# A change to a kernel

A Trainium2 kernel in Tile for eight cores. Each change is traced through the code before it is run; then its result is given, and at the end why.

## The inputs

From the reference program:

~~~python
D_MODEL = 1024
BATCH = 1
SEQ = 2048
DEPTH = 1
D_MIX = D_MODEL
D_A = D_MIX // 2
D_B = D_MIX - D_A
CHUNK = 128
H_A = 4
HD_A = D_A // H_A
H_B = 4
HD_B = D_B // H_B
CONV_W = 31
D_FF = 4 * D_MODEL
IN_COLS = 2 * D_A + 2 * D_B
EPS = 1e-6
kernel_name = "hybrid_sgu_conformer_conv_block"
_drawn_inputs = setup_float32
def setup_float32(seed: int = 0) -> dict:
    key = jax.random.key(0)
    ks = jax.random.split(key, 20)
    f32 = jnp.float32
    nrm = lambda k, shape, scale: jax.random.normal(k, shape, f32) * scale
    return {
        "x": jax.random.normal(ks[0], (BATCH, SEQ, D_MODEL), f32),
        "norm1_g": 1.0 + nrm(ks[1], (DEPTH, D_MODEL), 0.05),
        "w_in": nrm(ks[2], (DEPTH, D_MODEL, IN_COLS), D_MODEL ** -0.5),
        "sgu_ln_g": 1.0 + nrm(ks[3], (DEPTH, D_A), 0.05),
        "sgu_ln_b": nrm(ks[4], (DEPTH, D_A), 0.02),
        "sgu_w": nrm(ks[5], (DEPTH, H_A, CHUNK, CHUNK), CHUNK ** -0.5),
        "sgu_b": 1.0 + nrm(ks[6], (DEPTH, H_A, CHUNK), 0.1),
        "conv_w": nrm(ks[7], (DEPTH, CONV_W, D_B), CONV_W ** -0.5),
        "conv_b": nrm(ks[8], (DEPTH, D_B), 0.02),
        "conv_ln_g": 1.0 + nrm(ks[9], (DEPTH, D_B), 0.05),
        "conv_ln_b": nrm(ks[10], (DEPTH, D_B), 0.02),
        "w_out": nrm(ks[11], (DEPTH, D_MIX, D_MODEL), D_MIX ** -0.5),
        "norm2_g": 1.0 + nrm(ks[12], (DEPTH, D_MODEL), 0.05),
        "w_ff1": nrm(ks[13], (DEPTH, D_MODEL, D_FF), D_MODEL ** -0.5),
        "w_ff2": nrm(ks[14], (DEPTH, D_FF, D_MODEL), D_FF ** -0.5),
        "final_g": 1.0 + nrm(ks[15], (D_MODEL,), 0.05),
    }
def setup_float32(seed=0):
    import zlib
    import numpy as np
    out = dict(_drawn_inputs(seed))
    spreads = {}
    factors = {'sgu_ln_g': 4.247,
     'sgu_ln_b': 24.792,
     'conv_b': 4.045,
     'conv_ln_b': 7.055,
     'conv_ln_g': 3.636,
     'sgu_b': 2.922}
    for name, (base, spread) in spreads.items():
        noise = np.random.default_rng([zlib.crc32(name.encode()), seed]).standard_normal(out[name].shape)
        drawn = base * np.exp(spread * noise) if base else spread * noise
        out[name] = __import__('jax').numpy.asarray(drawn.astype(out[name].dtype))
    for name, factor in factors.items():
        out[name] = (out[name] * factor).astype(out[name].dtype)
    return out
def setup_inputs():
    return {k: jnp.asarray(v).astype(jnp.bfloat16) for k, v in setup_float32(0).items()}
~~~

## The kernel

This version passes the check below.

~~~python
import numpy as np
from concourse import bass, mybir
from concourse.libnrt import PhysicalAddress, get_dma_mask_from_physical, logical_to_physical_core_id
BF = mybir.dt.bfloat16
F32 = mybir.dt.float32
ACT = mybir.ActivationFunctionType
ALU = mybir.AluOpType
PE = mybir.EngineType.PE
ORDERED = {mybir.EngineType.PE, mybir.EngineType.Activation, mybir.EngineType.DVE}
EPS = 1e-6
TOK = 256
HALO = 32
SPANS = (("A", 0, 128, 1), ("B", 128, 64, 2), ("C", 192, 32, 4), ("D", 224, 32, 4))
NT = TOK + HALO
def input_shard_spec():
    return {}
def kernel(tc, ins, outs):
    nc = tc.nc
    out = outs[0]
    pid = nc.partition_id()
    prev = (pid + 7) % 8
    eye = np.eye(128, dtype=np.float32)
    tabA_np = np.concatenate([eye, np.triu(np.ones((128, 128), dtype=np.float32))], axis=1)
    S_np = np.zeros((128, 4, 128), dtype=np.float32)
    for i in range(4):
        for p in range(128):
            S_np[p, i, :] = -0.5 / 128
            S_np[p, i, 32 * i + p % 32] += 0.5
    I32_np = np.tile(np.eye(32, dtype=np.float32), (4, 1))
    tabB_np = np.concatenate([S_np.reshape(128, 512), I32_np], axis=1)
    pair_np = np.concatenate([np.tile(np.eye(64, dtype=np.float32), (2, 2)), np.tile(np.eye(32, dtype=np.float32), (4, 4))], axis=1) / 1024.0
    mask_np = np.ones((8, 128), dtype=np.float32)
    mask_np[0] = 0.0
    tabA_d = nc.inline_tensor(tabA_np, name="c_tabA")
    tabB_d = nc.inline_tensor(tabB_np, name="c_tabB")
    pair_d = nc.inline_tensor(pair_np, name="c_pair")
    mask_d = nc.inline_tensor(mask_np, name="c_mask")
    xr = ins["x"][0]
    with (
        tc.sbuf_pool(name="const", bufs=1) as cp,
        tc.sbuf_pool(name="w", bufs=11) as wp,
        tc.sbuf_pool(name="act", bufs=1) as ap,
        tc.sbuf_pool(name="tmp", bufs=2) as tp,
        tc.psum_pool(name="ps", bufs=8) as pp,
        tc.manual_schedule(engines=ORDERED),
    ):
        def psum(shape, dtype, name):
            return pp.tile(shape, dtype, name=name, tag="ps")
        xt = ap.tile([128, 2, 1024], BF, name="xt")
        xh = ap.tile([HALO, 1024], BF, name="xh")
        for t in range(2):
            nc.sync.dma_start(out=xt[:, t, :], in_=xr[bass.ds(pid * TOK + t * 128, 128), :])
        nc.sync.dma_start(out=xh[:], in_=xr[bass.ds(prev * TOK + (TOK - HALO), HALO), :])
        tabA = cp.tile([128, 256], BF, name="tabA")
        nc.gpsimd.dma_start(out=tabA[:], in_=tabA_d[:, :])
        ident = tabA[:, 0:128]
        tril = tabA[:, 128:256]
        vecs = ap.tile([32, 128], BF, name="vecs")
        vrow = {"norm1_g": 0, "norm2_g": 8}
        def load_vec(eng, nme, n):
            eng.dma_start(out=vecs[vrow[nme]:vrow[nme] + n, :], in_=ins[nme].rearrange("o (k p) -> (o k) p", p=128))
        load_vec(nc.scalar, "norm1_g", 8)
        cwr = ap.tile([124, 128], BF, name="cwr")
        nc.scalar.dma_start(out=cwr[:], in_=ins["conv_w"].rearrange("o k (c p) -> (o k c) p", p=128))
        load_vec(nc.scalar, "norm2_g", 8)
        hmask = cp.tile([HALO, 1], F32, name="hmask")
        nc.gpsimd.dma_start(out=hmask[:], in_=mask_d[bass.ds(pid, 1), 0:HALO].rearrange("o p -> p o"))
        tabB = cp.tile([128, 544], BF, name="tabB")
        nc.gpsimd.dma_start(out=tabB[:], in_=tabB_d[:, :])
        hvec = ap.tile([16, 128], BF, name="hvec")
        sgw = ap.tile([128, 4, 128], BF, name="sgw")
        sgb = ap.tile([1, 4, 128], BF, name="sgb")
        lng = cp.tile([128, 512], BF, name="lng")
        lnb = cp.tile([128, 512], BF, name="lnb")
        fgB = cp.tile([128, 1024], BF, name="fgB")
        fgq = {"A": fgB, "B": cp.tile([128, 512], BF, name="fg2"), "C": cp.tile([128, 256], BF, name="fg4")}
        fgq["D"] = fgq["C"]
        pairm = cp.tile([128, 256], F32, name="pairm")
        for i, nme in enumerate(("conv_b", "conv_ln_g", "conv_ln_b")):
            nc.gpsimd.dma_start(out=hvec[4 * i:4 * i + 4, :], in_=ins[nme].rearrange("o (k p) -> (o k) p", p=128))
        nc.gpsimd.dma_start(out=sgw[:], in_=ins["sgu_w"].rearrange("o h t s -> t (o h) s"))
        win_r = ins["w_in"].rearrange("o (k p) c -> p (o k) c", p=128)
        W = {}
        for nme in ("gate", "val", "v", "u"):
            W[nme] = wp.tile([128, 8, 512], BF, name="w_" + nme, tag="w")
        for nme, c0, h in (("gate", 1536, 0), ("val", 1024, 0), ("gate", 1536, 1), ("val", 1024, 1), ("v", 512, 0), ("v", 512, 1), ("u", 0, 0), ("u", 0, 1)):
            nc.sync.dma_start(out=W[nme][:, :, h * 256:(h + 1) * 256], in_=win_r[:, :, c0 + h * 256:c0 + (h + 1) * 256])
        wout_r = ins["w_out"].rearrange("o (k p) c -> p (o k) c", p=128)
        wo = []
        for n in range(2):
            wt = wp.tile([128, 8, 512], BF, name=f"wo{n}", tag="w")
            nc.sync.dma_start(out=wt[:], in_=wout_r[:, :, n * 512:(n + 1) * 512])
            wo.append(wt)
        w1_r = ins["w_ff1"].rearrange("o (k p) c -> p (o k) c", p=128)
        w1 = []
        for n in range(8):
            wt = wp.tile([128, 8, 512], BF, name=f"w1_{n}", tag="w")
            nc.sync.dma_start(out=wt[:], in_=w1_r[:, :, n * 512:(n + 1) * 512])
            w1.append(wt)
        w2_r = ins["w_ff2"].rearrange("o (k p) c -> p (o k) c", p=128)
        w2 = []
        for n in range(8):
            wt = wp.tile([128, 4, 1024], BF, name=f"w2_{n}", tag="w")
            nc.sync.dma_start(out=wt[:], in_=w2_r[:, n * 4:(n + 1) * 4, :])
            w2.append(wt)
        V, A, G, T = nc.vector, nc.scalar, nc.gpsimd, nc.tensor
        warm = cp.tile([128, 256], BF, name="warm")
        V.memset(warm[:], 0.0)
        ones1 = cp.tile([1, 128], BF, name="ones1")
        V.memset(ones1[:], 1.0)
        onesb = cp.tile([128, 128], BF, name="onesb")
        V.memset(onesb[:], 1.0)
        onesc = cp.tile([128, 1], BF, name="onesc")
        V.memset(onesc[:], 1.0 / 128)
        mhalf = cp.tile([128, 4], F32, name="mhalf")
        V.memset(mhalf[:], -0.5)
        epsc = cp.tile([128, 1], F32, name="epsc")
        V.memset(epsc[:], EPS)
        pwm = psum([128, 256], F32, "pwm")
        def busy(n):
            for _ in range(n):
                T.matmul(pwm[:], warm[:, 0:128], warm[:], start=True, stop=True)
        A.preload_act_table_set("sqrt_and_others")
        busy(25)
        junk = ap.tile([128, 1024], BF, name="junk")
        junk2 = ap.tile([128, 1024], BF, name="junk2")
        ss = cp.tile([128, 8], F32, name="ss")
        rr = cp.tile([128, 4], F32, name="rr")
        dr = ap.tile([128, 2, 128], BF, name="dr")
        drh = ap.tile([HALO, HALO], BF, name="drh")
        vc = cp.tile([128, 16], F32, name="vc")
        g1c = vc[:, 0:8]
        g2c = vc[:, 8:16]
        cwT = cp.tile([128, 31, 4], BF, name="cwT")
        def stats(src, P, i):
            A.activation(junk[:P, 0:512], src[:, 0:512], ACT.Square, accum_out=ss[:P, 2 * i:2 * i + 1])
            V.scalar_tensor_tensor(junk2[:P, 0:512], src[:, 512:1024], 1.0, src[:, 512:1024], ALU.mult, ALU.mult, accum_out=ss[:P, 2 * i + 1:2 * i + 2])
            V.tensor_scalar(ss[:P, 2 * i + 1:2 * i + 2], ss[:P, 2 * i + 1:2 * i + 2], 1.0 / 1024, EPS, ALU.mult, ALU.add)
            A.activation(rr[:P, i:i + 1], ss[:P, 2 * i:2 * i + 1], ACT.Sqrt, scale=1.0 / 1024, bias=ss[:P, 2 * i + 1:2 * i + 2])
        hT = ap.tile([128, 8, NT], BF, name="hT")
        pv = psum([128, 32], BF, "pv")
        T.transpose(pv[:, :16], vecs[:16, :], ident[:16, :16])
        V.tensor_copy(vc[:], pv[:, :16])
        pt = {}
        for t in range(2):
            for h in range(2):
                pt[t, h] = psum([128, 4, 128], F32, f"pt{t}{h}")
        def xT(t):
            for h in range(2):
                for kk in range(4):
                    k = 4 * h + kk
                    T.matmul(pt[t, h][:, kk, :], xt[:, t, k * 128:(k + 1) * 128], dr[:, t, :], start=True, stop=True)
        def hT_out(t):
            cs = slice(HALO + t * 128, HALO + (t + 1) * 128)
            for kk in (0, 2):
                V.tensor_tensor(hT[:, kk:kk + 2, cs], pt[t, 0][:, kk:kk + 2, :], g1c[:, kk:kk + 2].unsqueeze(2).broadcast_to([128, 2, 128]), ALU.mult)
            for kk in range(4):
                A.activation(hT[:, 4 + kk, cs], pt[t, 1][:, kk, :], ACT.Copy, scale=g1c[:, 4 + kk:5 + kk])
        for t in range(2):
            stats(xt[:, t, :], 128, t)
            V.reciprocal(rr[:, t:t + 1], rr[:, t:t + 1])
            V.tensor_scalar(dr[:, t, :], ident, rr[:, t:t + 1], None, ALU.mult)
            xT(t)
            busy(8)
        stats(xh[:], HALO, 2)
        V.reciprocal(rr[:HALO, 2:3], rr[:HALO, 2:3])
        V.tensor_scalar(drh[:], ident[:HALO, :HALO], rr[:HALO, 2:3], hmask[:], ALU.mult, ALU.mult)
        ph = psum([128, 8, HALO], F32, "ph")
        for k in range(8):
            T.matmul(ph[:, k, :], xh[:, k * 128:(k + 1) * 128], drh[:], start=True, stop=True)
        busy(8)
        hT_out(0)
        V.tensor_tensor(hT[:, :, 0:HALO], ph[:], g1c.unsqueeze(2).broadcast_to([128, 8, HALO]), ALU.mult)
        hT_out(1)
        pcw = psum([128, 124], BF, "pcw")
        T.transpose(pcw[:], cwr[:], ident[:124, :124])
        V.tensor_copy(cwT[:].rearrange("p k c -> p (k c)"), pcw[:])
        A.preload_act_table_set("gelu_and_others")
        I32 = tabB[:, 512:544]
        dgt = ap.tile([128, 4, 31, 32], BF, name="dgt", tag="e1")
        def build_dg(eng, c):
            eng.tensor_tensor(dgt[:, c], I32.unsqueeze(1).broadcast_to([128, 31, 32]),
                              cwT[:, :, c:c + 1].broadcast_to([128, 31, 32]), ALU.mult)
        build_dg(V, 0)
        build_dg(G, 2)
        build_dg(G, 3)
        G.dma_start(out=sgb[:], in_=ins["sgu_b"][:, :, :])
        G.dma_start(out=lng[:], in_=ins["sgu_ln_g"][:, :].broadcast_to([128, 512]))
        G.dma_start(out=lnb[:], in_=ins["sgu_ln_b"][:, :].broadcast_to([128, 512]))
        fg = ins["final_g"][:].unsqueeze(0)
        G.dma_start(out=fgB[:], in_=fg.broadcast_to([128, 1024]))
        for pc_, g_ in (("B", 2), ("C", 4)):
            q_, w_ = 128 // g_, 1024 // g_
            for n in range(g_):
                G.dma_start(out=fgq[pc_][q_ * n:q_ * n + q_, :], in_=fg[:, n * w_:(n + 1) * w_].broadcast_to([q_, w_]))
        G.dma_start(out=pairm[:], in_=pair_d[:, :])
        g = ap.tile([128, 4, NT], BF, name="g")
        pbuf = ap.tile([128, 2, 4, 512], BF, name="pbuf", tag="e0")
        vn = ap.tile([128, 2, 512], BF, name="vn")
        mixT = ap.tile([128, 8, TOK], BF, name="mixT")
        u = ap.tile([128, 4, TOK], BF, name="u")
        def gate_val(c):
            pg = psum([128, NT], F32, "pg")
            for k in range(8):
                T.matmul(pg[:], W["gate"][:, k, c * 128:(c + 1) * 128], hT[:, k, :], start=k == 0, stop=k == 7)
            th = tp.tile([128, NT], BF, name="th")
            A.activation(th[:], pg[:], ACT.Tanh, scale=0.5)
            pvl = psum([128, NT], F32, "pvl")
            for k in range(8):
                T.matmul(pvl[:], W["val"][:, k, c * 128:(c + 1) * 128], hT[:, k, :], start=k == 0, stop=k == 7)
            V.scalar_tensor_tensor(g[:, c, :], th[:], 1.0, pvl[:], ALU.add, ALU.mult)
        banks = {}
        def conv(c):
            p, c2 = divmod(c, 2)
            if c2 == 0:
                banks[p] = [psum([128, 2, TOK], F32, f"cv{i}") for i in range(4)]
            for q in range(8):
                for j in range(4):
                    k = 4 * q + j
                    if k > 30:
                        continue
                    for i in range(4):
                        r = slice(32 * i, 32 * i + 32)
                        T.matmul(banks[p][i][32 * j:32 * j + 32, c2, :], dgt[r, c, k, :], g[r, c, k + 2:k + 2 + TOK],
                                 start=q == 0, stop=(q == 7 or k == 27), tile_position=(32 * i, 32 * j))
        def conv_out(p):
            for i in range(4):
                src = banks[p][i][:].rearrange("p c t -> p (c t)")
                if i % 2 == 0:
                    A.copy(pbuf[:, p, i, :], src)
                else:
                    V.tensor_copy(pbuf[:, p, i, :], src)
        pvv = {}
        def vproj(t, ks):
            if 0 in ks:
                pvv[t] = psum([128, 512], F32, "pvv")
            for k in ks:
                T.matmul(pvv[t][:], hT[:, k, HALO + t * 128:HALO + (t + 1) * 128], W["v"][:, k, :], start=k == 0, stop=k == 7)
        def v_norm(t):
            gv = tp.tile([128, 512], F32, name="gv", tag="t2k", bufs=6)
            A.activation(gv[:], pvv[t][:], ACT.Gelu)
            st = tp.tile([128, 6], F32, name="st")
            mv = tp.tile([128, 2], F32, name="mv")
            rs = tp.tile([128, 1], F32, name="rs")
            V.bn_stats(st[:], gv[:])
            V.bn_aggr(mv[:], st[:])
            V.tensor_scalar(rs[:], mv[:, 1:2], EPS, None, ALU.add)
            G.tensor_tensor(rs[:], rs[:], mhalf[:, 0:1], ALU.pow)
            vtmp = tp.tile([128, 512], F32, name="vtmp", tag="t2k", bufs=6)
            V.scalar_tensor_tensor(vtmp[:], gv[:], mv[:, 0:1], lng[:], ALU.subtract, ALU.mult)
            V.scalar_tensor_tensor(vn[:, t, :], vtmp[:], rs[:], lnb[:], ALU.mult, ALU.add)
        pu = {}
        def uproj(c):
            c2 = c % 2
            if c2 == 0:
                pu[c // 2] = psum([128, 2, TOK], F32, "pu")
            for k in range(8):
                T.matmul(pu[c // 2][:, c2, :], W["u"][:, k, c * 128:(c + 1) * 128], hT[:, k, HALO:], start=k == 0, stop=k == 7)
            if c2 == 1:
                A.activation(u[:, c - 1:c + 1, :], pu[c // 2][:], ACT.Gelu)
        def mix(c):
            pm = psum([128, 2, TOK], F32, "pm")
            for c2 in range(2):
                for t in range(2):
                    o = pm[:, c2, t * 128:(t + 1) * 128]
                    T.matmul(o, vn[:, t, (c + c2) * 128:(c + c2 + 1) * 128], wT[:, c + c2, :], start=True, stop=False)
                    T.matmul(o, ones1[:], sgb[:, c + c2, :], start=False, stop=True)
            V.tensor_tensor(mixT[:, c:c + 2, :], u[:, c:c + 2, :], pm[:], ALU.mult)
        ccs, sqs, rs4s, dgr = {}, {}, {}, {}
        def combine(p):
            pc = psum([128, 2, 256], F32, "pc")
            for i in range(4):
                T.matmul(pc[:], tabB[:, i * 128:(i + 1) * 128], pbuf[:, p, i, :], start=i == 0, stop=i == 3)
            cc = tp.tile([128, 2, 256], F32, name="cc", tag="t2k", bufs=6)
            sq = tp.tile([128, 2, 256], BF, name="sq")
            for c2 in range(2):
                A.activation(sq[:, c2, :], pc[:, c2, :], ACT.Square, bias=cbc[:, 2 * p + c2:2 * p + c2 + 1])
            V.tensor_tensor(cc[:], pc[:], cbc[:, 2 * p:2 * p + 2].unsqueeze(2).broadcast_to([128, 2, 256]), ALU.add)
            ccs[p], sqs[p] = cc, sq
        def var(p):
            pvr = psum([128, 4], F32, "pvr")
            sqf = sqs[p][:].rearrange("p c t -> p (c t)")
            for m in range(4):
                T.matmul(pvr[:, m:m + 1], sqf[:, m * 128:(m + 1) * 128], onesc[:], start=True, stop=True)
            vs = tp.tile([128, 4], F32, name="vs")
            V.tensor_scalar(vs[:], pvr[:], EPS, None, ALU.add)
            rs4s[p] = tp.tile([128, 4], F32, name="rs4")
            G.tensor_tensor(rs4s[p][:], vs[:], mhalf[:], ALU.pow)
        def diag(p):
            dgr[p] = tp.tile([128, 4, 128], BF, name="d4")
            for m in range(4):
                V.tensor_scalar(dgr[p][:, m, :], ident, rs4s[p][:, m:m + 1], None, ALU.mult)
        def bcast(p):
            prb = psum([128, 512], F32, "prb")
            T.matmul(prb[:], onesb[:], dgr[p][:].rearrange("p m t -> p (m t)"), start=True, stop=True)
            z = tp.tile([128, 512], F32, name="z", tag="t2k", bufs=6)
            V.tensor_tensor(z[:], ccs[p][:].rearrange("p c t -> p (c t)"), prb[:], ALU.mult)
            for c2 in range(2):
                c = 2 * p + c2
                A.activation(mixT[:, 4 + c, :], z[:, c2 * 256:(c2 + 1) * 256], ACT.Silu, scale=hc[:, 4 + c:5 + c], bias=hc[:, 8 + c:9 + c])
        po = {}
        def wout(t, n, ks):
            if 0 in ks:
                po[t, n] = psum([128, 512], F32, f"po{t}{n}")
            for k in ks:
                T.matmul(po[t, n][:], mixT[:, k, t * 128:(t + 1) * 128], wo[n][:, k, :], start=k == 0, stop=k == 7)
        gate_val(0)
        build_dg(V, 1)
        gate_val(1)
        ph2 = psum([128, 16], BF, "ph2")
        T.transpose(ph2[:, 0:12], hvec[:12, :], ident[:12, :12])
        hc = cp.tile([128, 16], F32, name="hc")
        V.tensor_copy(hc[:, :12], ph2[:, :12])
        cb2 = cp.tile([128, 4], BF, name="cb2")
        V.tensor_scalar(cb2[:], ph2[:, 0:4], 2.0, None, ALU.mult)
        cen = cp.tile([128, 128], BF, name="cen")
        V.tensor_scalar(cen[:], ident, 0.5, -0.5 / 128, ALU.mult, ALU.add)
        conv(0)
        wT = cp.tile([128, 4, 128], BF, name="wT")
        pw = psum([128, 4, 128], BF, "pw")
        for h in range(4):
            T.transpose(pw[:, h, :], sgw[:, h, :], ident)
        V.tensor_tensor(wT[:], pw[:], tril.unsqueeze(1).broadcast_to([128, 4, 128]), ALU.mult)
        pcb = psum([128, 4], F32, "pcb")
        T.matmul(pcb[:], cen[:], cb2[:], start=True, stop=True)
        cbc = cp.tile([128, 4], F32, name="cbc")
        V.tensor_copy(cbc[:], pcb[:])
        gate_val(2)
        vproj(0, range(0, 4))
        conv(1)
        conv_out(0)
        gate_val(3)
        vproj(0, range(4, 8))
        v_norm(0)
        conv(2)
        vproj(1, range(0, 8))
        v_norm(1)
        uproj(0)
        conv(3)
        conv_out(1)
        uproj(1)
        combine(0)
        uproj(2)
        var(0)
        uproj(3)
        combine(1)
        diag(0)
        mix(0)
        var(1)
        bcast(0)
        mix(2)
        wout(0, 0, range(0, 4))
        diag(1)
        wout(0, 1, range(0, 4))
        bcast(1)
        wout(1, 0, range(0, 4))
        wout(1, 1, range(0, 4))
        x2 = ap.tile([128, 2, 1024], BF, name="x2")
        h2 = ap.tile([128, 8, TOK], BF, name="h2")
        f = ap.tile([128, 32, TOK], BF, name="f")
        def x2_half(t, n):
            sl = slice(n * 512, (n + 1) * 512)
            V.tensor_tensor(x2[:, t, sl], po[t, n][:], xt[:, t, sl], ALU.add)
        def h2_half(t, n):
            pt2 = psum([128, 4, 128], BF, "pt2")
            for kk in range(4):
                T.transpose(pt2[:, kk, :], x2[:, t, (4 * n + kk) * 128:(4 * n + kk + 1) * 128], ident)
            cs = slice(t * 128, (t + 1) * 128)
            if t == 0:
                for kk in range(4):
                    A.activation(h2[:, 4 * n + kk, cs], pt2[:, kk, :], ACT.Copy, scale=g2c[:, 4 * n + kk:4 * n + kk + 1])
            else:
                V.tensor_tensor(h2[:, 4 * n:4 * n + 4, cs], pt2[:], g2c[:, 4 * n:4 * n + 4].unsqueeze(2).broadcast_to([128, 4, 128]), ALU.mult)
        def ff1(pf, j2, j, ts):
            for k in range(8):
                T.matmul(pf[:, j2, ts], w1[j // 4][:, k, (j % 4) * 128:(j % 4 + 1) * 128], h2[:, k, ts], start=k == 0, stop=k == 7)
        def ff1_out(pf, j):
            rl = tp.tile([128, 2, TOK], F32, name="rl", tag="t2k", bufs=6)
            A.activation(rl[:], pf[:], ACT.Relu)
            V.tensor_tensor(f[:, j:j + 2, :], rl[:], rl[:], ALU.mult)
        wout(0, 0, range(4, 8))
        x2_half(0, 0)
        wout(0, 1, range(4, 8))
        x2_half(0, 1)
        h2_half(0, 0)
        wout(1, 0, range(4, 8))
        x2_half(1, 0)
        h2_half(0, 1)
        wout(1, 1, range(4, 8))
        x2_half(1, 1)
        h2_half(1, 0)
        pfs = [psum([128, 2, TOK], F32, "pf") for _ in range(2)]
        for j in range(2):
            ff1(pfs[0], j, j, slice(0, 128))
        h2_half(1, 1)
        for j in range(2):
            ff1(pfs[1], j, j + 2, slice(0, 128))
        for j in range(4):
            ff1(pfs[j // 2], j % 2, j, slice(128, 256))
            if j % 2:
                ff1_out(pfs[j // 2], j - 1)
        r2 = cp.tile([128, 2], F32, name="r2")
        ss2 = cp.tile([128, 2], F32, name="ss2")
        for t in range(2):
            A.activation(junk[:], x2[:, t, :], ACT.Square, accum_out=ss2[:, t:t + 1])
            V.tensor_scalar(r2[:, t:t + 1], ss2[:, t:t + 1], 1.0 / 1024, EPS, ALU.mult, ALU.add)
            V.reciprocal(r2[:, t:t + 1], r2[:, t:t + 1])
        x2q, r2q = {"A": x2[:, 0, :]}, {"A": r2[:, 0:1]}
        for nme, t0, q_, g_ in SPANS[1:]:
            w_ = 1024 // g_
            x2q[nme] = ap.tile([128, w_], BF, name="x2q" + nme)
            r2q[nme] = cp.tile([128, 1], F32, name="r2q" + nme)
            for n in range(g_):
                G.dma_start(out=x2q[nme][q_ * n:q_ * n + q_, :], in_=x2[t0 - 128:t0 - 128 + q_, 1, n * w_:(n + 1) * w_])
                G.dma_start(out=r2q[nme][q_ * n:q_ * n + q_, :], in_=r2[t0 - 128:t0 - 128 + q_, 1:2])
        for j in range(4, 32, 2):
            pf = psum([128, 2, TOK], F32, "pf")
            for j2 in range(2):
                ff1(pf, j2, j + j2, slice(0, 256))
            ff1_out(pf, j)
        ss3 = cp.tile([128, 4], F32, name="ss3")
        r3 = cp.tile([128, 4], F32, name="r3")
        evA = ap.tile([128, 8, 1024], BF, name="evA")
        evB = ap.tile([128, 8, 512], BF, name="evB", tag="e0")
        evC = ap.tile([128, 2, 8, 256], BF, name="evC", tag="e1")
        ev = {"A": evA[:], "B": evB[:], "C": evC[:, 0], "D": evC[:, 1]}
        G.memset(evA[:], 0.0)
        G.memset(evB[:], 0.0)
        G.memset(evC[:], 0.0)
        y, x3 = {}, {}
        for nme, t0, q_, g_ in SPANS:
            w_ = 1024 // g_
            if nme == "A":
                y[nme] = ap.tile([128, w_], BF, name="yA", tag="junk2")
                x3[nme] = ap.tile([128, w_], F32, name="x3A")
            else:
                y[nme] = tp.tile([128, w_], BF, name="y" + nme, tag="d4" if nme == "D" else "sq")
                x3[nme] = tp.tile([128, w_], F32, name="x3" + nme, tag="t2k", bufs=6)
        dst = out.rearrange("o (r t) d -> t (o r) d", r=8)
        def norm_sq(i):
            nme = SPANS[i][0]
            A.activation(junk[:, :x3[nme].shape[1]], x3[nme][:], ACT.Square, accum_out=ss3[:, i:i + 1])
        def norm_out(i):
            nme, t0, q_, g_ = SPANS[i]
            if g_ > 1:
                pss = psum([128, 1], F32, "pss")
                T.matmul(pss[:], pairm[:, 0:128] if g_ == 2 else pairm[:, 128:256], ss3[:, i:i + 1], start=True, stop=True)
                A.activation(r3[:, i:i + 1], pss[:], ACT.Sqrt, bias=epsc[:])
            else:
                A.activation(r3[:, i:i + 1], ss3[:, i:i + 1], ACT.Sqrt, scale=1.0 / 1024, bias=epsc[:])
            V.reciprocal(r3[:, i:i + 1], r3[:, i:i + 1])
            V.scalar_tensor_tensor(y[nme][:], x3[nme][:], r3[:, i:i + 1], fgq[nme][:], ALU.mult, ALU.mult)
        pb = {}
        def ff2_piece(i, ks):
            nme, t0, q_, g_ = SPANS[i]
            w_ = 1024 // g_
            if 0 in ks:
                pb[i] = psum([128, w_], F32, "pb")
            for k in ks:
                for n in range(g_):
                    T.matmul(pb[i][q_ * n:q_ * n + q_, :], f[:, k, t0:t0 + q_], w2[k // 4][:, k % 4, n * w_:(n + 1) * w_],
                             start=k == 0, stop=k == 31, tile_position=(0, q_ * n))
        def piece_x3(i):
            nme = SPANS[i][0]
            V.scalar_tensor_tensor(x3[nme][:], pb[i][:], r2q[nme][:], x2q[nme][:], ALU.mult, ALU.add)
        pa = [psum([128, 512], F32, f"pa{n}") for n in range(2)]
        for n in range(2):
            sl = slice(n * 512, (n + 1) * 512)
            for k in range(32):
                T.matmul(pa[n][:], f[:, k, 0:128], w2[k // 4][:, k % 4, sl], start=k == 0, stop=k == 31)
            V.scalar_tensor_tensor(x3["A"][:, sl], pa[n][:], r2[:, 0:1], x2[:, 0, sl], ALU.mult, ALU.add)
        norm_sq(0)
        norm_out(0)
        for i in range(1, 4):
            ff2_piece(i, range(0, 16))
            if i > 1:
                norm_out(i - 1)
            ff2_piece(i, range(16, 32))
            piece_x3(i)
            norm_sq(i)
        norm_out(3)
        order = "ABCD"
        with tc.collective(replica_groups=[list(range(8))], shared_outs=[evA[:], evB[:], evC[:]], sems=4) as cc_:
            for arm in tc.SwitchCoreId([mybir.EngineType.Pool]):
                rank = arm.logical % 8
                phys = [logical_to_physical_core_id(arm.logical - rank + r, arm.node_id_4) for r in range(8)]
                to = PhysicalAddress.from_phys(phys[0])
                masks = [get_dma_mask_from_physical(p, phys[0]) for p in phys]
                for i, nme in enumerate(order):
                    cc_.remote_dma(ev[nme][:, rank, :], y[nme][:], remote_sem=cc_.sems[i], pid=to.pnc, routing_id=to.rid, dma_engine_mask=masks[rank])
                if rank == 0:
                    for i, nme in enumerate(order):
                        cc_.wait_inc(cc_.sems[i], sum(bin(m).count("1") for m in masks), acquire=[ev[nme]])
            for i, (nme, t0, q_, g_) in enumerate(SPANS):
                w_ = 1024 // g_
                for n in range(g_):
                    eng = nc.scalar if n % 2 else nc.sync
                    eng.dma_start(out=dst[t0:t0 + q_, :, n * w_:(n + 1) * w_], in_=ev[nme][q_ * n:q_ * n + q_, :, :])
~~~

## The check

Each version is built for the chip and then run in the instruction-level simulator with its race detector on. The run must end, and the outputs must be finite and agree with the reference within bounds. A version can fail by a data race, a semaphore race, a deadlock, NaN or inf, wrong values, a read of memory that it has not written, or a refusal by the build. The simulator fills memory that was never written with NaN and refuses most reads of bytes that still belong to an earlier tile. Tile gives a tile its slot at its first write; tiles of one tag take their slots in the order in which the code first writes them, while other ready work may be reordered; a deadlock over slots is found when the kernel is built.

## Change 1, to the kernel above

~~~diff
--- before.py
+++ after.py
@@ -424,10 +424,11 @@
         evB = ap.tile([128, 8, 512], BF, name="evB", tag="e0")
         evC = ap.tile([128, 2, 8, 256], BF, name="evC", tag="e1")
         ev = {"A": evA[:], "B": evB[:], "C": evC[:, 0], "D": evC[:, 1]}
-        G.memset(evA[:], 0.0)
-        G.memset(evB[:], 0.0)
-        G.memset(evC[:], 0.0)
         y, x3 = {}, {}
+        rows = xr.rearrange("(r p) d -> p r d", p=128)
+        G.dma_start(out=evA[:], in_=rows[:, 0:8, :])
+        G.dma_start(out=evB[:], in_=rows[:, 0:8, 0:512])
+        G.dma_start(out=evC[:].rearrange("p a r d -> p (a r) d"), in_=rows[:, :, 0:256])
         for nme, t0, q_, g_ in SPANS:
             w_ = 1024 // g_
             if nme == "A":
~~~

### Trace

1. The single hunk removes three Pool memsets of zero over `evA`, `evB` and `evC`. It adds a view `rows` of the input and three Pool-queue DMAs that fill the same tiles from x. Touched: untagged `evA`, `evB` on tag e0 (earlier tile `pbuf`), `evC` on tag e1 (earlier tile `dgt`), and reads of `ins["x"]`. No PSUM bank, pool size, collective semaphore or tile size changes.

2. Shapes. `xr = ins["x"][0]` is [2048, 1024], and nothing in the kernel rebinds `xr`. `rearrange("(r p) d -> p r d", p=128)` gives [128, 16, 1024].
   - `rows[:, 0:8, :]` is [128, 8, 1024], and `evA` is [128, 8, 1024].
   - `rows[:, 0:8, 0:512]` is [128, 8, 512], equal to `evB`.
   - `evC` is [128, 2, 8, 256]; merging a and r gives [128, 16, 256], equal to `rows[:, :, 0:256]`. The merge is of adjacent contiguous dims (2048 = 8*256), and partitions stay in dim 0.

   The largest source row is 15*128+127 = 2047, inside x. Both sides are bf16, so no cast occurs.

3. Legality and size on the software descriptor path. Each last dim is contiguous: runs of 2048, 1024 and 512 bytes. The run counts are 128*8 = 1024, 1024 and 128*16 = 2048, or 64, 64 and 128 data descriptors per side per engine when spread over sixteen engines. The Trainium skill's hang page warns of overfilling the Pool queue's descriptor carveout of 16 KiB per partition. At 16 bytes each, 2048 descriptors are 32 KiB a side, against sixteen partitions of ring a side. There is room.

4. Do the DMAs reach slots still owned by earlier tiles? `evB` is 8*512*2 = 8192 bytes and `pbuf` is 2*4*512*2 = 8192. The last reader of `pbuf` is `combine(1)` on PE. `evC` is 8192 bytes and `dgt` 4*31*32*2 = 7936; its last reader is `conv(3)`. The first write of each new tile is now the DMA rather than the memset, and it waits for the same release. `combine(1)` waits on nothing that follows these DMAs: its inputs are `pbuf`, `tabB` and `cbc`. Pool's power ops for `var` belong to `rs4s` and read neither tile. No wait cycle appears.

5. Could a late local fill on rank 0 overwrite a peer's rows? Unlike a memset, a DMA finishes well after its issue, and the skill's DMA page says that only the full completion semaphore means the data landed; shared queues give no order. The question is whether the collective's entry waits for that semaphore. `shared_outs=[evA[:], evB[:], evC[:]]` names all three filled tiles, so the entry depends on their writers. The writers are ordinary Tile instructions, and Tile tracks DMA completion in its own clock domains. Peers write only after entry, through `cc_.remote_dma(ev[nme][:, rank, :], ...)`. How the ready signals are emitted is not printed; the declared dependency is what the code shows.

6. Rank 0's values. First trip: rank 0 sends y of A into `ev["A"][:, 0, :]`; a middle trip, rank 4, goes to `[:, 4, :]`; the last, rank 7, to `[:, 7, :]`. All 128 partitions are covered, with widths 1024, 512, 256 and 256 for A to D. C takes `evC[:, 0]` and D takes `evC[:, 1]`. Every byte of x placed there is replaced. `cc_.wait_inc(cc_.sems[i], sum(...), acquire=[ev[nme]])` makes rank 0 wait for all eight before the output DMAs. The local fill adds nothing to `cc_.sems`, so the counts are unmoved.

7. Ranks 1 to 7 receive nothing, yet the closing loop runs outside the arm and stores `ev` to `dst`. They formerly stored zeros and now store rows of x, which are finite and written. The store follows the local DMA by the tile dependency on `ev`, so no unwritten read occurs. Do these values count? The old version stored zeros for the whole output on those cores, so those outputs could not have been compared directly with the reference. A sum over cores would have passed before and fail now; that rule is not printed. However, the kernel gathers all eight shares to core 0, a step needless under summing. The result therefore reads as core 0's.

8. Neighbours on Pool: the `x2q` and `r2q` DMAs come before, the remote sends after. The new DMAs share no bytes with the `x2q` and `r2q` DMAs; the remote sends write into the same `ev` tiles on core 0, which is step 5's question. Reading x beside the early `xt` loads is read with read.

9. The riskiest access is the asynchronous fill of rank 0's `ev` before remote writes; `shared_outs` closes it. The remaining doubt is the value kept on the other ranks, which the gather makes irrelevant. The forecast is a pass.

Verdict before the run: it passes the check (chance of passing: 82 in 100).

### Result

The version passed the check.

## Why change 1 passed

A near version read memory that it had not written, or went out of bounds:

~~~text
concourse.bass_interp.WorkerFailure: Worker process crashed during simulation: 5 (exit code 1)
Worker 5 raised RuntimeError: Attempt to read data for sbuf tensor evB_1590 (id: 126) accessed memory that's potentially conflicting with
- pbuf_350 (line 198, id: 61)
~~~

From that version to this one:

~~~diff
--- before.py
+++ after.py
@@ -426,4 +426,8 @@
         ev = {"A": evA[:], "B": evB[:], "C": evC[:, 0], "D": evC[:, 1]}
         y, x3 = {}, {}
+        rows = xr.rearrange("(r p) d -> p r d", p=128)
+        G.dma_start(out=evA[:], in_=rows[:, 0:8, :])
+        G.dma_start(out=evB[:], in_=rows[:, 0:8, 0:512])
+        G.dma_start(out=evC[:].rearrange("p a r d -> p (a r) d"), in_=rows[:, :, 0:256])
         for nme, t0, q_, g_ in SPANS:
             w_ = 1024 // g_
~~~

The place most easily broken is the closing loop. It stands outside the `SwitchCoreId` arm, so every core runs `in_=ev[nme][q_ * n:q_ * n + q_, :, :]`. Every `remote_dma` targets `phys[0]`, so cores 1 to 7 never receive a row. Their `ev` tiles hold only what a local instruction wrote.

In the parent that was the three memsets; here it is the three `G.dma_start` fills, which match the tiles: [128, 8, 1024], [128, 8, 512] and, merged, [128, 16, 256]. The near version lacks exactly these fills and the view `rows` that they read. Its worker 5 was refused on `evB`, which shares tag e0 with `pbuf` (8192 bytes per partition each): with no local write, the bytes were still `pbuf`'s. `evC` over `dgt` on e1 would likely be refused too (not run). `evA` has no earlier tile on its tag, so a refused read of never-written memory is likely there (the message does not show one).

On core 0, `shared_outs` is taken to put the fills before the peers' rows (how is not printed), and `acquire=[ev[nme]]` holds the output reads for the announced count, so x is replaced. The rows of x left on the other cores passed the check. The deciding rule, that bytes still belong to the earlier tile until a write of the new tile covers them, comes from the check's description and the message.

On a chip. No chip run of this version is shown, and a pass in the simulator leaves that open.

The trace in hindsight. Step 7 decided it: the stores run on every core and the local fill is what makes them legal; step 4 had matched `evB` and `pbuf` at 8192 bytes on one slot. Step 9 ranks core 0's fill against the peers' writes as riskiest, whereas the near version broke on a core that receives nothing. Step 5 rested on unprinted ready signals, and step 7's view that the output "reads as core 0's" was an inference. The pass settles that rows of x on cores 1 to 7 do no harm in the check, and that the simulator reported no race between fill and arrival.

To carry over. When the initial fill of a gather buffer is removed or replaced, check the cores that receive nothing: if they still read the buffer, some local write must cover every byte, above all where its tag held an earlier tile.
